# A change to a kernel

A Trainium2 kernel in Tile. Each change is traced through the code before it is run; then its result is given, and at the end why.

## The inputs

From the reference program:

~~~python
D_MODEL = 1024
BATCH = 1
SEQ = 512
DEPTH = 1
CHUNK = 64
Q_BLOCK = 128
EPS = 1e-6
ROPE_THETA = 10000.0
MLA_HEADS = 8
MLA_Q_RANK = 384
MLA_KV_RANK = 256
MLA_NOPE = 64
MLA_ROPE = 32
MLA_V = 64
GLA_HEADS = 4
GLA_DK = 64
GLA_DV = 128
GLA_GATE_RANK = 16
GLA_TAU = 16.0
N_BRANCH = 2
PEER_HEADS = 8
PEER_NKEYS = 128
PEER_HALF = 128
PEER_TOPK = 16
PEER_BLOCK = 128
PEER_EXPERTS = PEER_NKEYS * PEER_NKEYS
IN_SIZES = (MLA_Q_RANK, MLA_KV_RANK, MLA_ROPE, GLA_HEADS * GLA_DK, GLA_HEADS * GLA_DK, GLA_HEADS * GLA_DV, GLA_GATE_RANK, GLA_HEADS * GLA_DV, N_BRANCH * D_MODEL)
IN_WIDTH = sum(IN_SIZES)
kernel_name = 'hybrid_mla_gla_peer_block'
_drawn_inputs = setup_inputs
def setup_inputs(seed: int = 0) -> dict:
    key = jax.random.key(seed)
    ks = jax.random.split(key, 24)
    L, D = DEPTH, D_MODEL
    f32 = jnp.float32
    def nrm(k, shape, fan_in):
        return jax.random.normal(k, shape, f32) * (fan_in ** -0.5)
    def gain(k, shape):
        return 1.0 + 0.01 * jax.random.normal(k, shape, f32)
    x = jax.random.normal(ks[0], (BATCH, SEQ, D), f32)
    offset = jax.random.randint(ks[1], (BATCH, 1), 0, 4096, dtype=jnp.int32)
    positions = offset + jnp.arange(SEQ, dtype=jnp.int32)[None, :]
    return {
        'x': x,
        'positions': positions,
        'g_mix': gain(ks[2], (L, D)),
        'w_in': nrm(ks[3], (L, D, IN_WIDTH), D),
        'g_q_lat': gain(ks[4], (L, MLA_Q_RANK)),
        'w_qb': nrm(ks[5], (L, MLA_Q_RANK, MLA_HEADS * (MLA_NOPE + MLA_ROPE)), MLA_Q_RANK),
        'g_kv_lat': gain(ks[6], (L, MLA_KV_RANK)),
        'w_kvb': nrm(ks[7], (L, MLA_KV_RANK, MLA_HEADS * (MLA_NOPE + MLA_V)), MLA_KV_RANK),
        'w_a2': nrm(ks[8], (L, GLA_GATE_RANK, GLA_HEADS * GLA_DK), GLA_GATE_RANK),
        'b_a2': 0.1 * jax.random.normal(ks[9], (L, GLA_HEADS * GLA_DK), f32),
        'g_gla': gain(ks[10], (L, GLA_HEADS, GLA_DV)),
        'w_branch_a': nrm(ks[11], (L, MLA_HEADS * MLA_V, D), MLA_HEADS * MLA_V),
        'w_branch_b': nrm(ks[12], (L, GLA_HEADS * GLA_DV, D), GLA_HEADS * GLA_DV),
        'w_out': nrm(ks[13], (L, D, D), D),
        'g_ffn': gain(ks[14], (L, D)),
        'w_peer_q': nrm(ks[15], (L, D, PEER_HEADS * 2 * PEER_HALF), D),
        'peer_sub_keys': nrm(ks[16], (L, PEER_HEADS, 2, PEER_NKEYS, PEER_HALF), PEER_HALF),
        'peer_u': nrm(ks[17], (L, PEER_EXPERTS, D), D),
        'peer_v': nrm(ks[18], (L, PEER_EXPERTS, D), PEER_HEADS * PEER_TOPK),
        'g_final': gain(ks[19], (D,)),
    }
def setup_inputs(seed=0):
    import zlib
    import numpy as np
    out = dict(_drawn_inputs(seed))
    spreads = {}
    factors = {'g_mix': 7.426,
     'g_q_lat': 35.08,
     'g_kv_lat': 38.502,
     'b_a2': 3.729,
     'g_gla': 44.556,
     'g_ffn': 64.0,
     'g_final': 32.226}
    for name, (base, spread) in spreads.items():
        noise = np.random.default_rng([zlib.crc32(name.encode()), seed]).standard_normal(out[name].shape)
        drawn = base * np.exp(spread * noise) if base else spread * noise
        out[name] = jnp.asarray(drawn.astype(out[name].dtype))
    for name, factor in factors.items():
        out[name] = (out[name] * factor).astype(out[name].dtype)
    return out
~~~

## The kernel

This version passes the check below. Parts that the changes do not touch are left out, as marked.

~~~python
import math
from contextlib import ExitStack
import numpy as np
import concourse.bass as bass
import concourse.tile as tile
from concourse import mybir
from concourse._compat import with_exitstack
F32 = mybir.dt.float32
F32R = mybir.dt.float32r
BF = mybir.dt.bfloat16
F16 = mybir.dt.float16
I32 = mybir.dt.int32
U32 = mybir.dt.uint32
AF = mybir.ActivationFunctionType
OP = mybir.AluOpType
AX = mybir.AxisListType
PSUM = bass.MemoryType.PSUM
DRAM = bass.MemoryType.DRAM
D = 1024
T = 512
NC_D = D // 128
CHUNK = 64
EPS = 1e-6
QR, KVR, NOPE, ROPE, HV = 384, 256, 64, 32, 64
MH = 8
GH, GDK, GDV, GRANK, TAU = 4, 64, 128, 16, 16.0
PH, NK, TOPK = 8, 128, 16
NEG = -3.0e38
NA = 5
NF = 5
XAT = 120
VH, VL = 4, 3
CB = 4
VB = 4
PSH = ()
P15 = 8
AMID = (13, 15)
G1, GO = 0.125, 0.5
LEAD = 3000.0
GX, LAG = 3, 1
K1, K2 = (1, 3), (2, 7)
XB = 3
WB = 3
NGATE = 10
EARLY = list(range(16 - NGATE, 16))
FILL = (8, 1, 3)
FS, FV = (0, 0, 0, 0), (0, 2, 0, 2)
GT = 128
ND = T - GT
GC = 0.125
GBUF = 4
LEAVE = 8
BEFORE = 3
INV_FREQ = [float.fromhex(s) for s in (
# ... lines 55 to 58 left out
PAIRS = [TOPK // (a + 1) for a in range(TOPK)]
OFFS = [sum(PAIRS[:a]) for a in range(TOPK)]
NCAND = sum(PAIRS)
C_ID, C_IOTA = 0, 128
C_IND, C_INVF, C_SGN, C_STEP = 256, 258, 259, 260
C_GMIX, C_GQ, C_GKV, C_GGLA, C_GFFN = 276, 284, 287, 289, 293
NCONST = 301
def _consts():
    c = np.zeros((128, C_GMIX), np.float32)
    c[:, C_ID:C_ID + 128] = np.eye(128, dtype=np.float32)
    j = np.arange(128)
    c[:, C_IOTA:C_IOTA + 128] = j[None, :]
    c[:, C_IND] = j < CHUNK
    c[:, C_IND + 1] = j >= CHUNK
    c[:, C_INVF] = np.array(INV_FREQ, np.float32)[j % 16]
    c[:, C_SGN] = np.where(j % 32 < 16, -1.0, 1.0)
    c[:, C_STEP:C_STEP + TOPK] = [0] + PAIRS[:-1]
    return c
def _chunk_mask():
    j = np.arange(128)
    return ((j[:, None] > j[None, :]) & (j[:, None] // CHUNK == j[None, :] // CHUNK)).astype(np.float32)
def layout(x, positions, g_mix, w_in, g_q_lat, w_qb, g_kv_lat, w_kvb, w_a2, b_a2, g_gla, w_branch_a,
           w_branch_b, w_out, g_ffn, w_peer_q, peer_sub_keys, peer_u, peer_v, g_final):
    a = {}
    ct = np.ascontiguousarray
    def col(v):
        return ct(v.reshape(-1, 128).T)
# ... lines 86 to 104 left out
    kv = w_kvb[0].reshape(2, 128, MH, 128)
    a["wk"] = ct(kv[..., :64].reshape(2, 128, 4, 128).transpose(1, 2, 0, 3))
    a["wv"] = ct(kv[..., 64:].reshape(2, 128, 512).transpose(1, 0, 2))
    a["wa2"] = np.concatenate([w_a2[0], b_a2], axis=0)
    wa = w_branch_a[0].reshape(4, 128, 8, 128).transpose(2, 1, 0, 3)
    wb = w_branch_b[0].reshape(4, 128, 8, 128).transpose(2, 1, 0, 3)
    a["wab"] = ct(np.concatenate([wa, wb], axis=2))
    a["wo"] = ct(w_out[0].reshape(NC_D, 128, 8, 128).transpose(2, 1, 0, 3))
    a["wpq"] = ct(w_peer_q[0].reshape(NC_D, 128, 16, 128).transpose(2, 1, 0, 3))
    a["keys"] = ct(peer_sub_keys[0].reshape(16, 128, 128).transpose(2, 0, 1))
    a["u"] = ct(peer_u[0].reshape(128, 128, NC_D, 128).transpose(0, 3, 2, 1))
    a["uv"] = np.concatenate([peer_u[0], peer_v[0]], axis=1)
    a["v"] = ct(peer_v[0].reshape(128, 128, D))
    return a
def _free(x):
    n = 1
    for d in list(x.shape)[1:]:
        n *= d
    return n
class Metered:
    def __init__(self, engine, cost):
        self._engine, self._cost, self.ns = engine, cost, 0.0
    def __getattr__(self, name):
        f = getattr(self._engine, name)
        if not callable(f):
            return f
        def call(*args, **kw):
            self.ns += self._cost(name, args, kw)
            return f(*args, **kw)
        return call
def _dve_ns(name, args, kw):
    aps = [x for x in list(args) + list(kw.values()) if hasattr(x, "shape")]
    if not aps or name == "dma_start":
        return 0.0
    n = max(_free(x) for x in aps)
    short = all(x.dtype == F16 for x in aps if _free(x) == n)
    if name in ("tensor_tensor", "tensor_add") and short:
        n /= 2
    if name in ("tensor_scalar", "tensor_copy"):
        n /= 4 if short else 2
    return 110.0 + 1.13 * n
def _pe_ns(name, args, kw):
    if name == "transpose":
        return 112.0
    if name != "matmul":
        return 0.0
    out, w = args[0], args[1]
    n = _free(out)
    if w.dtype == F32:
        return 2 * max(112.0, n / 1.2 + 4)
    if w.dtype == F16:
        return n / 2.4 + 4.0
    return max(107.0, n / 2.4) + 13.0
@with_exitstack
def body(ctx, tc, a, out):
    nc = tc.nc
    pe, act, dve, pool, sp = (Metered(nc.tensor, _pe_ns), nc.scalar, Metered(nc.vector, _dve_ns), nc.gpsimd, nc.sync)
    ctx.enter_context(tc.manual_schedule())
    sb = ctx.enter_context(tc.tile_pool(name="sb", bufs=1))
    dr = ctx.enter_context(tc.tile_pool(name="dr", bufs=1, space=DRAM))
    ps = ctx.enter_context(tc.tile_pool(name="ps", bufs=1, space=PSUM))
    NT = T // 128
    cst = sb.tile([128, NCONST], F32, name="cst")
    ones = sb.tile([128, 128], F32, name="ones")
    ident = cst[:, C_ID:C_ID + 128]
    def cc(i, n=1):
        return cst[:, i:i + n]
    queue, raws, ready = [], {}, {}
    pos_of = {}
    state = {"loaded": 0, "split": 0}
    def want(key, src, n, view):
        pos_of[key] = len(queue)
        queue.append((key, src, n, view))
    def load_one():
        i = state["loaded"]
        if i < len(queue):
            raw = sb.tile([128, 1024], F32, name="raw", bufs=3)
            sp.dma_start(raw[:, :queue[i][2]], queue[i][1])
            raws[i] = raw
            state["loaded"] += 1
    half = []
    lo_home = [pool]
    def split_hi():
        i = state["split"]
        key, _, n, view = queue[i]
        raw = raws.pop(i)
        hi = sb.tile([128, 1024], F32R, name="whi", bufs=WB)
        lo = sb.tile([128, 1024], F32R, name="wlo", bufs=WB)
        act.activation(hi[:, :n], raw[:, :n], AF.Copy)
        half.append((key, n, view, raw, hi, lo))
        state["split"] += 1
    def split_lo(lo_eng=None):
        key, n, view, raw, hi, lo = half.pop(0)
        (lo_eng or lo_home[0]).tensor_tensor(lo[:, :n], raw[:, :n], hi[:, :n], op=OP.subtract)
        ready[key] = (view(hi[:, :n]), view(lo[:, :n]))
        load_one()
    def split_one(lo_eng=None):
        split_hi()
        split_lo(lo_eng)
    later = []
    def run(n=1000):
        for _ in range(n):
            if later:
                later.pop(0)()
    def weights(key):
        while half:
            split_lo()
        while state["split"] < min(pos_of[key] + 2, len(queue)):
            split_one()
        run(1)
        return ready.pop(key)
    def v8(x):
        return x.rearrange("p (c m) -> p c m", m=128)
    def w1(mt):
        want(("w1", mt), a["w1"][mt].rearrange("p c m -> p (c m)"), 1024, v8)
# ... lines 220 to 245 left out
    for e in range(len(AMID), 128):
        want(("u", e), a["u"][e].rearrange("p c m -> p (c m)"), 1024, v8)
    def mm3(out, w, x, first, last):
        pe.matmul(out, w[0], x[0], start=first, stop=False)
        pe.matmul(out, w[0], x[1], start=False, stop=False)
        pe.matmul(out, w[1], x[0], start=False, stop=last)
    def acc(out, ws, xs):
        n = len(ws)
        for i, (w, x) in enumerate(zip(ws, xs)):
            mm3(out, w, x, i == 0, i == n - 1)
    def pairs(hl, n):
        return [(hl[0][:, c], hl[1][:, c]) for c in range(n)]
    def pmm(name="pmm"):
        return ps.tile([128, T], F32, name=name, bufs=4 if name == "pmm" else 2)
    fx = ExitStack()
    fr = fx.enter_context(tc.tile_pool(name="fr", bufs=1))
    tp = [fr, 6]
    def tmp(dt=F32, n=T):
        return tp[0].tile([128, n], dt, name="tmp", bufs=tp[1])
    def split(hi, lo, src, lo_eng=None):
        act.activation(hi, src, AF.Copy)
        (lo_eng or dve).tensor_tensor(lo, src, hi, op=OP.subtract)
    def split_gain(dst, c, src, gain):
        act.activation(dst[0][:, c], src, AF.Copy, scale=gain)
        dve.scalar_tensor_tensor(dst[1][:, c], src, gain, dst[0][:, c], op0=OP.mult, op1=OP.subtract)
    def rstd(sq, n, r, defer=False):
        p = pmm("pst")
        pe.matmul(p, ones, sq, start=True, stop=True)
        ms = tmp()
        dve.tensor_scalar(ms, p, 1.0 / n, EPS, op0=OP.mult, op1=OP.add)
        def first():
            act.activation(r, ms, AF.Ln)
            act.activation(r, r, AF.Exp, scale=-0.5)
        def second():
            u = tmp()
            dve.scalar_tensor_tensor(u, r, -0.5, r, op0=OP.mult, op1=OP.mult)
            dve.tensor_tensor(u, u, ms, op=OP.mult)
            dve.scalar_tensor_tensor(r, u, 1.5, r, op0=OP.add, op1=OP.mult)
# ... lines 284 to 288 left out
    def squares(tiles):
        s = None
        for x in tiles:
            q = tmp()
            act.activation(q, x, AF.Square)
            if s is None:
                s = q
            else:
                dve.tensor_tensor(s, s, q, op=OP.add)
        return s
    xT = fr.tile([128, NC_D, T], F32, name="x16")
# ... lines 300 to 307 left out
    wa2 = fr.tile([GRANK + 1, GH * GDK], F32, name="wa2")
    pool.dma_start(wa2, a["wa2"])
    tri = fr.tile([128, 128], F32, name="tri")
    pool.dma_start(tri, a["tri"])
    pool.memset(ones, 1.0)
    h = [sb.tile([128, NC_D, T], F32R, name="act_hi"), sb.tile([128, NC_D, T], F32R, name="act_lo")]
    hx = pairs(h, NC_D)
    ssx = fr.tile([128, T], F32, name="rB", bufs=2)
# ... lines 316 to 318 left out
    def input_square(c):
        q = tmp() if c else ssx
        act.activation(q, xT[:, c], AF.Square)
        if c:
            dve.tensor_tensor(ssx, ssx, q, op=OP.add)
    later += [lambda c=c: [input_square(2 * c), input_square(2 * c + 1)] for c in range(4)]
    def further(key):
        if not half and state["split"] <= min(pos_of[key] + 2, len(queue) - 1):
            split_hi()
    def proj(key, xs=None, bank="pmm"):
        w = weights(key)
        p = pmm(bank)
        acc(p if key[0] != "u" else p[:, GT:], pairs(w, NC_D), xs or hx)
        if key[0] != "u":
            further(key)
        return p
    qlt = [fr.tile([128, 3, T], F32, name="t1"), fr.tile([128, 2, T], F32, name="t2")]
    ql = [qlt[0][:, i] for i in range(3)] + [qlt[1][:, i] for i in range(2)]
    rX = sb.tile([128, T], F32, name="r2")
    cosT = fr.tile([128, T], F32, name="cosT")
    sinT = fr.tile([128, T], F32, name="sinT")
    def rope_tables():
        pool.dma_start(posi, bass.AP(tensor=a["pos"].tensor, offset=a["pos"].offset, ap=[[0, 128], [1, T]]))
        two_pi = 2.0 * math.pi
        c1 = round(two_pi * 2 ** 9) / 2 ** 9
# ... lines 344 to 348 left out
        dve.tensor_scalar(ang, ang, cc(C_INVF), None, op0=OP.mult)
# ... lines 350 to 358 left out
        dve.tensor_scalar(sinT, ang, cc(C_SGN), None, op0=OP.mult)
        dve.scalar_tensor_tensor(ang, ang, -1.0, ang, op0=OP.mult, op1=OP.max)
        dve.tensor_scalar(cosT, ang, -1.0, math.pi / 2, op0=OP.mult, op1=OP.add)
        def sines():
            act.activation(sinT, sinT, AF.Sin)
            act.activation(cosT, cosT, AF.Sin)
# ... lines 365 to 379 left out
    for tt in range(NT):
        pe.matmul(rc[:, tt:tt + 1], rX[0:1, tt * 128:(tt + 1) * 128], ones[0:1, 0:1], start=True, stop=True)
    rcol = fr.tile([128, NT], F32, name="rcol")
    dve.tensor_copy(rcol, rc[:, :NT])
    lrT = fr.tile([128, T], F32, name="lrT")
# ... lines 385 to 394 left out
    la = sb.tile([128, NT, 256], F32, name="la")
    z = sb.tile([128, NT, 256], F32, name="kd")
    pv = [pmm() for _ in range(NT)]
    pk = [pmm("pk") for _ in range(2)]
    gv = fr.tile([128, NT, 512], F32, name="t6")
    kT = fr.tile([128, MH, T], F32, name="big2")
    for c in range(NC_D):
# ... lines 402 to 404 left out
        for tt in range(NT):
# ... lines 406 to 412 left out
        if c == 2:
            rq = fr.tile([128, T], F32, name="rB", bufs=2)
            rkv = fr.tile([128, T], F32, name="rB", bufs=2)
            qn = [fr.tile([128, 3, T], F32R, name="t3"), fr.tile([128, 3, T], F32R, name="t4")]
            knt = fr.tile([128, 4, T], F32R, name="t5")
            kn = [knt[:, 0:2], knt[:, 2:4]]
            def latent_norm(i):
                d, k, r, gcol = (qn, i, rq, C_GQ + i) if i < 3 else (kn, i - 3, rkv, C_GKV + i - 3)
                t = tmp()
                dve.scalar_tensor_tensor(t, ql[i], cc(gcol), r, op0=OP.mult, op1=OP.mult)
                split(d[0][:, k], d[1][:, k], t, dve)
# ... lines 424 to 433 left out
    for tt in range(NT):
# ... lines 435 to 437 left out
    act.activation(z, z, AF.Exp, scale=-1.0)
    act.activation(z, z, AF.Ln, bias=1.0)
    dve.scalar_tensor_tensor(la, z, -1.0 / TAU, la, op0=OP.mult, op1=OP.add)
    sgq = fr.tile([128, 6, T], F32, name="x16")
    sg, gq = sgq[:, 0:4], sgq[:, 4:6]
    kd = sb.tile([128, NT, 256], F32, name="kd")
    dec = fr.tile([128, 16], F32, name="dec")
# ... lines 445 to 447 left out
    for tt in range(NT):
# ... lines 449 to 456 left out
        for tt in range(NT):
# ... lines 458 to 465 left out
    st = fr.tile([128, 8, 2, 128], F32, name="t2")
    def gla_state(c):
        tt, r = c // 2, (c % 2) * 64
# ... lines 469 to 480 left out
    yb32 = fr.tile([128, 4, T], F32, name="t1")
    gsqs = []
    def gla_out(hd):
        if not gsqs:
            gsqs.append(fr.tile([128, 4, T], F32, name="t3"))
        gsq = gsqs[0]
        hp, s = divmod(hd, 2)
        p = pmm("pk")
        for c in range(8):
            pe.matmul(p[:, c * 64:c * 64 + 64], st[s * 64:s * 64 + 64, c, hp], gq[s * 64:s * 64 + 64, hp, c * 64:c * 64 + 64],
                      start=True, stop=True)
        act.activation(gsq[:, hd], p, AF.Square)
        dve.scalar_tensor_tensor(yb32[:, hd], p, cc(C_GGLA + hd), sg[:, hd], op0=OP.mult, op1=OP.mult)
    rg = {}
    def gla_norm(heads):
        gsq = gsqs[0]
        for hd in heads:
            rg[hd] = fr.tile([128, T], F32, name="rB", bufs=2)
        for hd in heads:
            p = pmm("pst")
            pe.matmul(p, ones, gsq[:, hd], start=True, stop=True)
            dve.tensor_scalar(gsq[:, hd], p, 1.0 / GDV, EPS, op0=OP.mult, op1=OP.add)
        for hd in heads:
            act.activation(rg[hd], gsq[:, hd], AF.Ln)
        for hd in heads:
            act.activation(rg[hd], rg[hd], AF.Exp, scale=-0.5)
    def gla_scale(hd):
        r = rg[hd]
        u = tmp()
        dve.scalar_tensor_tensor(u, r, -0.5, r, op0=OP.mult, op1=OP.mult)
        pool.tensor_tensor(u, u, gsqs[0][:, hd], op=OP.mult)
        later.append(lambda: gla_scaled(hd, u))
    def gla_scaled(hd, u):
        r = rg[hd]
        dve.scalar_tensor_tensor(r, u, 1.5, r, op0=OP.add, op1=OP.mult)
        pool.tensor_tensor(yb32[:, hd], yb32[:, hd], r, op=OP.mult)
    between = [lambda c=c: gla_state(c) for c in range(8)] + [lambda hd=hd: gla_out(hd) for hd in range(4)]
    qT = fr.tile([128, MH, T], F32, name="big1")
# ... lines 519 to 557 left out
    vt = fr.tile([128, NT, 512], F32, name="t7")
    for tt in range(NT):
        ts = slice(tt * 128, (tt + 1) * 128)
# ... lines 561 to 566 left out
    scale = (NOPE + ROPE) ** -0.5
    ya32 = fr.tile([128, 4, T], F32, name="t2")
    both = fr.tile([128, 2 * NT, T], F32, name="x16")
    probs = {}
    po = [None]
    def scores(hd):
        pr = both[:, (hd % 2) * NT:(hd % 2 + 1) * NT]
        st4 = fr.tile([128, 16], F32, name="stat", bufs=3)
# ... lines 575 to 585 left out
    gated = dr.tile([16, 128, T], F32, name="gated")
# ... lines 587 to 603 left out
    def piece(n):
        for _ in range(n):
            next(gates, None)
    def fill(n):
        while half:
            split_lo()
        while gpend:
            i, p = gpend.pop(0)
            t = tmp()
            dve.tensor_tensor(t, p, rX, op=OP.mult)
            sp.dma_start(gated[i], t)
        piece(n)
    scores(0)
    def normalise(hd):
        pr, st4 = probs[hd]
        dve.reciprocal(st4[:, 12:16], st4[:, 8:12])
        for i in range(NT):
            n = (i + 1) * 128
            dve.tensor_scalar(pr[:, i, :n], pr[:, i, :n], st4[:, 12 + i:13 + i], None, op0=OP.mult)
    def values(hd):
        pr, _ = probs.pop(hd)
# ... lines 625 to 627 left out
        pt = fr.tile([128, NT, T], F32, name="t5" if hd % 2 else "t6")
# ... lines 629 to 644 left out
    for hd in range(MH):
# ... lines 646 to 648 left out
        if hd in (0, 2):
# ... lines 650 to 654 left out
        if hd in (1, 3):
            gla_scale(hd - 1)
        fill(FILL[2])
        if hd == 4:
            run()
            yb = [fr.tile([128, 4, T], F32R, name="t3"), fr.tile([128, 4, T], F32R, name="t4")]
# ... lines 661 to 669 left out
    for _ in gates:
        fill(0)
    fill(0)
    ya = [fr.tile([128, 4, T], F32R, name="t5"), fr.tile([128, 4, T], F32R, name="t6")]
    for c in range(4):
        split(ya[0][:, c], ya[1][:, c], ya32[:, c], dve)
    mg = [fr.tile([128, NC_D, T], F32R, name="big1"), fr.tile([128, NC_D, T], F32R, name="big2")]
    x2 = fr.tile([128, NC_D, T], F32, name="x16")
    sp.dma_start(x2, a["xT"])
    gin = {}
    def gate_load(i):
        if i in EARLY:
            gin[i] = tmp()
            sp.dma_start(gin[i], gated[i])
# ... lines 684 to 707 left out
    h2 = [[fr.tile([128, 4, T], F32R, name=n) for n in ("t3", "t4")], [fr.tile([128, 4, T], F32R, name=n) for n in ("t5", "t6")]]
    h2x = [(h2[0][c // 4][:, c % 4], h2[1][c // 4][:, c % 4]) for c in range(NC_D)]
    ss = fr.tile([128, T], F32, name="rB", bufs=2)
    mgx = pairs(mg, NC_D)
    for mt in range(8):
        p = proj(("wo", mt), mgx)
        dve.tensor_tensor(x2[:, mt], x2[:, mt], p, op=OP.add)
        act.activation(h2x[mt][0], x2[:, mt], AF.Copy, scale=cc(C_GFFN + mt))
        dve.scalar_tensor_tensor(h2x[mt][1], x2[:, mt], cc(C_GFFN + mt), h2x[mt][0], op0=OP.mult, op1=OP.subtract)
        if mt == 0:
            act.activation(ss, x2[:, mt], AF.Square)
        else:
            q = tmp()
            act.activation(q, x2[:, mt], AF.Square)
            dve.tensor_tensor(ss, ss, q, op=OP.add)
    r2 = sb.tile([128, T], F32, name="r2")
    hn = [sb.tile([128, NC_D, T], F32R, name="act_hi"), sb.tile([128, NC_D, T], F32R, name="act_lo")]
    h2d = [(hn[0][:, c, GT:], hn[1][:, c, GT:]) for c in range(NC_D)]
    def normed(c):
        q = tmp()
        dve.scalar_tensor_tensor(q[:, GT:], x2[:, c, GT:], cc(C_GFFN + c), r2[:, GT:], op0=OP.mult, op1=OP.mult)
        split(h2d[c][0], h2d[c][1], q[:, GT:], pool)
    x2d = dr.tile([128, NC_D, ND], F32, name="x2d")
    sp.dma_start(x2d, x2[:, :, GT:])
    srt = sb.tile([128, NT, 16, TOPK], F32, name="la")
    idx = sb.tile([128, NT, 16, TOPK], U32, name="kd")
    keys = fr.tile([128, 16, 128], F32, name="t7")
    sp.dma_start(keys, a["keys"])
    qq = {}
    def product_keys(mt):
        sc = pmm("pk")
        q = qq.pop(mt)
        for tt in range(NT):
            ts = slice(tt * 128, (tt + 1) * 128)
            pe.matmul(sc[:, ts], q[:, ts], keys[:, mt], start=True, stop=True)
        for tt in range(NT):
# ... lines 744 to 751 left out
    hd = dr.tile([2, 128, D], F32, name="hd")
    ht = [fr.tile([128, D], F32, name=n) for n in ("t2", "big2")]
    dg = fr.tile([128, NC_D, 128], F32, name="t1")
    for c in range(NC_D):
        pool.tensor_tensor(dg[:, c], ident, cc(C_GFFN + c).to_broadcast([128, 128]), op=OP.mult)
    r2c = sb.tile([128, NT], F32, name="r2c")
    def columns_of():
        rc = pmm("pst")
        for tt in range(NT):
            pe.matmul(rc[:, tt:tt + 1], r2[0:1, tt * 128:(tt + 1) * 128], ones[0:1, 0:1], start=True, stop=True)
        act.activation(r2c, rc[:, :NT], AF.Copy)
    def rows_of(i):
        ph = pmm("pst")
        for c in range(4):
            pe.matmul(ph[:, c * 128:(c + 1) * 128], x2[:, 4 * i + c, :GT], dg[:, 4 * i + c], start=True, stop=True)
        act.activation(ht[0][:, i * 512:(i + 1) * 512], ph, AF.Copy, scale=r2c[:, 0:1])
        if i:
            sp.dma_start(hd[0], ht[0])
    def plain_rows_of(i):
        ph = pmm("pst")
        for c in range(4):
            pe.transpose(ph[:, c * 128:(c + 1) * 128], x2[:, 4 * i + c, :GT], ident)
        act.activation(ht[1][:, i * 512:(i + 1) * 512], ph, AF.Copy)
        if i:
            sp.dma_start(hd[1], ht[1])
    aside = [columns_of] + [lambda i=i: rows_of(i) for i in range(2)] + [lambda i=i: plain_rows_of(i) for i in range(2)]
    ups = iter(range(128))
    pend = []
    def up():
        e = next(ups, None)
        if e is not None:
            pend.append((e, proj(("u", e), h2d, "pk")))
    def pieces():
        while True:
            e = next(ups, None)
            if e is None:
                return
            while half:
                split_lo()
            while ("u", e) not in ready:
                split_one()
            w = ready.pop(("u", e))
            p = pmm()
            for c, (x, y) in enumerate(zip(pairs(w, NC_D), h2d)):
                mm3(p[:, GT:], x, y, c == 0, c == NC_D - 1)
                if c == NC_D - 1:
                    pend.append((e, p))
                yield e, c
    todo = pieces()
    left = [128]
    def some(n):
        for _ in range(n):
            if left[0]:
                e, c = next(todo)
                if c == 2 and state["split"] <= pos_of["u", e] + 2:
                    split_hi()
                if c == NC_D - 1:
                    left[0] -= 1
    place = []
    NB = [128]
    gad = dr.tile([NB[0], 128, ND], F32, name="gad")
    def up_out(keep=0):
        while len(pend) > keep:
            e, p = pend.pop(0)
            if not place:
                g = tmp(n=ND)
            elif e < NB[0]:
                g = place[0].tile([128, ND], F32, name="gx", bufs=GX)
            else:
                g = ga[e] = dn.tile([128, ND], F32, name="gf", bufs=NF)
            act.activation(g, p[:, GT:], AF.Gelu)
            if e < NB[0]:
                act.dma_start(gad[e], g)
    for mt in range(16):
        if mt in AMID:
            some(NC_D)
            up_out()
        p = proj(("wpq", mt), h2x)
        if 3 <= mt < 3 + NC_D:
            normed(mt - 3)
        if mt > 2 and aside:
            aside.pop(0)()
        if mt == 0:
            rstd(ss, D, r2, defer=True)
# ... lines 836 to 843 left out
    for _ in range(2):
# ... lines 845 to 850 left out
    for tt in range(NT):
        dve.tensor_scalar(srt[:, tt], srt[:, tt], r2c[:, tt:tt + 1], None, op0=OP.mult)
    fx.close()
    pa = ax.enter_context(tc.tile_pool(name="pa", bufs=1))
    place.append(pa)
    gp = pa
    hrep, gout = (gp.tile([128, D], F32, name=n) for n in ("hrep", "gout"))
    sp.dma_start(hrep, hd[0])
    sp.dma_start(gout, hd[1])
    gidx = gp.tile([128, 128], I32, name="gidx")
    ggat = gp.tile([128, 128], F32, name="ggat")
    gact = gp.tile([128, 128], F32, name="gact")
    gsteps = [129]
    def gather():
        rows = {}
        def fetch(n):
            if n < 128:
                rows[n] = gp.tile([128, 2 * D], F32, name="rows", bufs=GBUF)
                pool.indirect_dma_start(out=rows[n], out_offset=None, in_=a["uv"],
                                        in_offset=bass.IndirectOffsetOnAxis(ap=gidx[:, n:n + 1], axis=0))
        for n in range(GBUF - 2):
            fetch(n)
        yield
        for n in range(129):
            gsteps[0] -= 1
            if n < 128:
                fetch(n + GBUF - 2)
                r, g = rows[n][:, :D], gact[:, n:n + 1]
                dve.scalar_tensor_tensor(r, r, 1.0, hrep, op0=OP.mult, op1=OP.mult, accum_out=g)
                act.activation(g, g, AF.Gelu)
                act.activation(g, g, AF.Copy, scale=ggat[:, n:n + 1])
            if n:
                dve.scalar_tensor_tensor(gout, rows.pop(n - 1)[:, D:], gact[:, n - 1:n], gout, op0=OP.mult, op1=OP.add)
            yield
    gathering = gather()
    owed = [0.0]
    def gathered(n):
        owed[0] += n
        while owed[0] >= 1.0:
            owed[0] -= 1.0
            next(gathering, None)
    rx = ExitStack()
    pr = rx.enter_context(tc.tile_pool(name="pr", bufs=1))
    NS = PH * TOPK
    i1T, i2T, gh, gl = [pr.tile([128, ND], F16, name=n) for n in ("i1T", "i2T", "gh", "gl")]
    TB = 32
    EG = 4
    gd = dr.tile([128 // EG, 128, T // TB, EG * TB], F32, name="gd")
    GS = 2.0 ** 15
    def route(tt):
        s4 = srt[:, tt].rearrange("p (h s) k -> p h s k", s=2)
        fi = pr.tile([128, 16, TOPK], F16, name="fi")
        dve.tensor_copy(fi, idx[:, tt])
        fi = fi.rearrange("p (h s) k -> p h s k", s=2)
        kx = pr.tile([128, 3, TOPK, PH, TOPK], F16, name="kx")
        d1 = pr.tile([128, PH, TOPK], F16, name="d1")
        dve.tensor_copy(d1[:, :, 0:1], fi[:, :, 0, 0:1])
        dve.tensor_tensor(d1[:, :, 1:], fi[:, :, 0, 1:], fi[:, :, 0, :15], op=OP.subtract)
        spread_k = [128, TOPK, PH, TOPK]
        cand = pr.tile([128, PH, NCAND], F32, name="cand")
# ... lines 911 to 916 left out
        best = pr.tile([128, PH, TOPK], F32, name="best")
        pos = pr.tile([128, PH, TOPK], U32, name="pos")
        ge = pr.tile([128, TOPK, NS], F16, name="ge")
# ... lines 920 to 939 left out
        g = pr.tile([128, PH, TOPK], F32, name="gate")
        sm = pr.tile([128, 2, PH], F32, name="gsum")
        dve.tensor_tensor(g, best, best[:, :, 0:1].to_broadcast([128, PH, TOPK]), op=OP.subtract)
        act.activation(g, g, AF.Exp)
        pf = pr.tile([128, NS], F16, name="pf")
# ... lines 945 to 947 left out
        e1 = pr.tile([128, NS], F32, name="e1")
        e2 = pr.tile([128, NS], F32, name="e2")
        cb = pr.tile([128, NS], F16, name="cb")
# ... lines 951 to 972 left out
        while n > 1:
            dve.tensor_tensor(m2[:, :n], m2[:, :n], m2[:, n:2 * n], op=OP.add)
            n //= 2
        yield
        dve.tensor_tensor(e2, m2[:, 0], m2[:, 1], op=OP.add)
        for _ in range(6):
            yield
        if tt == 0:
            dve.scalar_tensor_tensor(e1, e1, float(NK), e2, op0=OP.mult, op1=OP.add)
            dve.tensor_copy(gidx, e1)
            dve.tensor_copy(ggat, g.rearrange("p h k -> p (h k)"))
            return
        ts = slice(tt * 128 - GT, (tt + 1) * 128 - GT)
        p = pmm()
        for i, x in enumerate((e1, e2, g.rearrange("p h k -> p (h k)"))):
            pe.transpose(p[:, i * 128:(i + 1) * 128], x, ident)
        act.activation(i1T[:, ts], p[:, :128], AF.Copy)
        act.activation(i2T[:, ts], p[:, 128:256], AF.Copy)
        act.activation(gh[:, ts], p[:, 256:384], AF.Copy, scale=GS)
        dve.scalar_tensor_tensor(gl[:, ts], p[:, 256:384], GS, gh[:, ts], op0=OP.mult, op1=OP.subtract)
    SPT = TB // 8
    gst, hot = {}, {}
    def onehot(o):
        full = [128, 4, 128, 2]
        it = iota[:, None].to_broadcast(full)
        t0 = 8 * o - GT
        def col(x):
            return x[:, t0:t0 + 8].rearrange("p (g t) -> p g t", t=2)[:, :, None, :].to_broadcast(full)
        e1, e2, eh, el = [pr.tile([128, 4, 128, 2], F16, name=n, bufs=b) for n, b in (("x1", XB), ("x2", 1), ("xh", XB), ("xl", XB))]
        dve.tensor_tensor(e2, it, col(i2T), op=OP.is_equal)
        (pool if o % 4 in PSH else dve).tensor_tensor(el, e2, col(gl), op=OP.mult)
        dve.tensor_tensor(eh, e2, col(gh), op=OP.mult)
        dve.tensor_tensor(e1, it, col(i1T), op=OP.is_equal)
        hot[o] = e1, eh, el
    def spread(o):
        tb, k = divmod(o, SPT)
        if k == 0:
            gst[tb] = pr.tile([128, 128, TB], F32, name="gs", bufs=2)
        gs = gst[tb]
        e1, eh, el = hot.pop(o)
        for q in range(2):
            p = ps.tile([128, 4, 128], F32, name="pst" if q else "pk", bufs=2)
            for i in range(4):
                g, t = 2 * q + i // 2, i % 2
                pe.matmul(p[:, i], eh[:, g, :, t], e1[:, g, :, t], start=True, stop=False)
                pe.matmul(p[:, i], el[:, g, :, t], e1[:, g, :, t], start=False, stop=True)
            act.activation(gs[:, :, 8 * k + 4 * q:8 * k + 4 * q + 4], p.rearrange("p t i -> p i t"), AF.Copy,
                           scale=1.0 / GS)
        if k == SPT - 1:
            parts = 4 if tb == T // TB - 1 else 1
            n = 128 // parts
            for i in range(parts):
                act.dma_start(gd[i * n // EG:(i + 1) * n // EG, :, tb].rearrange("g p x -> p g x"),
                              gs[:, i * n:(i + 1) * n].rearrange("p (g j) t -> p g (j t)", j=EG))
    up_out()
    split_hi()
    iota = pr.tile([128, 128, 2], F16, name="iota")
    act.activation(iota, cc(C_IOTA, 128)[:, :, None].to_broadcast([128, 128, 2]), AF.Copy)
    step = pr.tile([128, TOPK, NS], F16, name="step")
    act.activation(step, cc(C_STEP, TOPK)[:, :, None].to_broadcast([128, TOPK, NS]), AF.Copy)
    begun = pe.ns - LEAD, dve.ns
    def fill():
        while left[0] and pe.ns - begun[0] < dve.ns - begun[1]:
            some(1)
            while half:
                split_lo()
            up_out(LAG)
    for tt in range(GT // 128 + 1):
        for _ in route(tt):
            if tt:
                gathered(G1)
            fill()
    rt, due = None, 0.0
    O0, NO = GT // 8, T // 8
    for o in range(O0, NO + 1):
        if o < NO:
            if o == O0 or o % 16 == 0:
                for _ in rt or ():
                    fill()
                rt = route(o // 16 + 1) if o // 16 + 1 < NT else None
                rate = 24.0 / (min(16, 16 - o % 16) - 1)
            onehot(o)
            fill()
            due += rate
            while due >= 1.0:
                due -= 1.0
                if rt and next(rt, 1):
                    rt = None
                fill()
        if o > O0:
            spread(o - 1)
        gathered(GO)
        fill()
    rx.close()
    dn = ax.enter_context(tc.tile_pool(name="dn", bufs=1))
    NG = 128 // EG
    NTB = ND // TB
    NBK = ND // 128
    ga = {}
    vst, vraw, gts, cs = {}, {}, {}, {}
    rest = -(128 - left[0] + LEAVE) % EG
    NB[0] = 128 - left[0] + LEAVE + rest
# ... lines 1075 to 1087 left out
    def v_load(queue=sp):
        n = vpos[0]
        if n < 128:
            vraw[n] = dn.tile([128, D], F32, name="vraw", bufs=VB)
            queue.dma_start(vraw[n], a["v"][order[n]])
            vpos[0] += 1
    def v_hi(n):
        if n < 128:
            hi = dn.tile([128, D], F32R, name="vhi", bufs=VH)
            act.activation(hi, vraw[n], AF.Copy)
            vst[n] = hi, None
    def v_lo(n):
        if n < 128:
            lo = dn.tile([128, D], F32R, name="vlo", bufs=VL)
            dve.tensor_tensor(lo, vraw.pop(n), vst[n][0], op=OP.subtract)
            vst[n] = vst[n][0], lo
            v_load()
    def g_load(n, queue=sp):
        if n < NG:
            gts[n] = dn.tile([128, NTB, EG, TB], F32, name="gt", bufs=2)
            queue.dma_start(gts[n], gd[seq[n], :, GT // TB:].rearrange("p b (j t) -> p b j t", j=EG))
    def weigh(n):
        if n < 128:
            e = order[n]
            x3 = ga[e].rearrange("p (b t) -> p b t", t=TB)
            dve.tensor_tensor(x3, x3, gts[n // EG][:, :, n % EG], op=OP.mult)
            if n % EG == EG - 1:
                g_load(n // EG + 2)
    def c_hi(n):
        if n < 128:
            hi = dn.tile([128, ND], F32R, name="chi", bufs=CB)
            act.activation(hi, ga[order[n]], AF.Copy)
            cs[n] = hi, None
    def c_lo(n):
        if n < 128:
            lo = dn.tile([128, ND], F32R, name="clo", bufs=VL)
            dve.tensor_tensor(lo, ga.pop(order[n]), cs[n][0], op=OP.subtract)
            cs[n] = cs[n][0], lo
            used.add(order[n])
    def refill(queue=sp):
        while made[0] < len(kept) and (made[0] < NA or kept[made[0] - NA] in used):
            e = kept[made[0]]
            ga[e] = dn.tile([128, ND], F32, name="ga", bufs=NA)
            queue.dma_start(ga[e], gad[e])
            made[0] += 1
    def ups_due(n):
        wanted = sum(e >= NB[0] for e in order[:n])
        k = 0
        while made[1] + k < len(fresh) and (made[1] + k < NF or fresh[made[1] + k - NF] in used) and (
                k < 1 or made[1] + k < wanted):
            k += 1
        return k
    def trail(n):
        while left[0] > n:
            some(NC_D)
            while half:
                split_lo()
            gathered(GC)
            up_out()
    sums = {}
    def products(n, b, d):
        hi, lo = (x[:, b * 128:(b + 1) * 128] for x in cs[n])
        vh, vl = (x[:, d * 512:(d + 1) * 512] for x in vst[n])
        if n == 0:
            sums[b, d] = pmm("pmm" if b < 2 else "pst")
        p = sums[b, d]
        pe.matmul(p, hi, vh, start=n == 0, stop=False, skip_group_check=True)
        pe.matmul(p, lo, vh, start=False, stop=False, skip_group_check=True)
        pe.matmul(p, hi, vl, start=False, stop=n == 127, skip_group_check=True)
    def down(n):
        for b in range(NBK):
            for d in range(2):
                products(n, b, d)
    trail(LEAVE + rest - 1)
    for _ in range(VB):
# ... lines 1163 to 1178 left out
    for _ in range(2):
# ... lines 1180 to 1183 left out
    fin = dn.tile([128, 4, 8], F32, name="fin")
    def finish(row, halves):
        f = fin[:, row]
        o = gp.tile([128, 2 * D], F32, name="rows", bufs=GBUF)[:, :D]
# ... lines 1188 to 1201 left out
    ENDS = 2
    AHEAD = 8
    for n in range(128 - ENDS):
# ... lines 1205 to 1216 left out
        if n == XAT:
            x2v = [sb.tile([128, 1024], F32, name="raw", bufs=3).rearrange("p (c t) -> p c t", t=128) for _ in range(NBK)]
            for b in range(NBK):
                sp.dma_start(x2v[b], x2d[:, :, b * 128:(b + 1) * 128])
        if n == XAT + 3:
            gfin = dn.tile([128, D], F32, name="vraw", bufs=VB)
# ... lines 1223 to 1230 left out
    for _ in gathering:
# ... lines 1232 to 1242 left out
_INS = ['x', 'positions', 'g_mix', 'w_in', 'g_q_lat', 'w_qb', 'g_kv_lat', 'w_kvb', 'w_a2', 'b_a2', 'g_gla', 'w_branch_a',
        'w_branch_b', 'w_out', 'g_ffn', 'w_peer_q', 'peer_sub_keys', 'peer_u', 'peer_v', 'g_final']
def kernel(**inputs):
# ... lines 1246 to 1249 left out
    aps = {n: nc.dram_tensor(f"in_{n}", v.shape, mybir.dt.from_np(v.dtype), kind="ExternalInput").ap()
           for n, v in arrays.items()}
    out = nc.dram_tensor("out_t", (T, D), F32, kind="ExternalOutput").ap()
# ... lines 1253 to 1258 left out
~~~

## The check

Each version is built for the chip and then run in the instruction-level simulator with its race detector on. The run must end, and the outputs must be finite and agree with the reference within bounds. A version can fail by a data race, a semaphore race, a deadlock, NaN or inf, wrong values, a read of memory that it has not written, or a refusal by the build. The simulator fills memory that was never written with NaN and refuses most reads of bytes that still belong to an earlier tile. Tile gives a tile its slot at its first write; tiles of one tag take their slots in the order in which the code first writes them, while other ready work may be reordered; a deadlock over slots is found when the kernel is built. The race detector takes semaphore waits and drains, with what follows from them, as order. Queue order serves between TensorE's matmuls and transposes, except in the row-tile case below; on another engine it does not order a compute instruction's write after an earlier compute instruction's read, whatever the distance. It also counts as data races, when nothing orders them, two engines on one PSUM bank and 32-partition quadrant, reads included; two matmuls from different row tiles of one tiling mode into one bank and quadrant; and two Pool instructions in which different Q7 cores both read or both write the same 16 partitions, the cores being counted from each operand's start partition. A wait on an engine's compute instruction covers its earlier compute instructions. Most reads of SBUF or PSUM bytes last written under another tensor's name are refused, padding included.

## Change 1, to the kernel above

~~~diff
--- before.py
+++ after.py
@@ -35,7 +35,7 @@
 PSH = ()
 P15 = 8
 AMID = (13, 15)
-G1, GO = 0.125, 0.5
+GO = 0.9
 LEAD = 3000.0
 GX, LAG = 3, 1
 K1, K2 = (1, 3), (2, 7)
@@ -47,6 +47,8 @@
 FS, FV = (0, 0, 0, 0), (0, 2, 0, 2)
 GT = 128
 ND = T - GT
+GU = 32
+GD = GT + GU
 GC = 0.125
 GBUF = 4
 LEAVE = 8
@@ -113,6 +115,7 @@
     a["wpq"] = ct(w_peer_q[0].reshape(NC_D, 128, 16, 128).transpose(2, 1, 0, 3))
     a["keys"] = ct(peer_sub_keys[0].reshape(16, 128, 128).transpose(2, 0, 1))
     a["u"] = ct(peer_u[0].reshape(128, 128, NC_D, 128).transpose(0, 3, 2, 1))
+    a["ur"] = ct(peer_u[0])
     a["uv"] = np.concatenate([peer_u[0], peer_v[0]], axis=1)
     a["v"] = ct(peer_v[0].reshape(128, 128, D))
     return a
@@ -328,7 +331,7 @@
     def proj(key, xs=None, bank="pmm"):
         w = weights(key)
         p = pmm(bank)
-        acc(p if key[0] != "u" else p[:, GT:], pairs(w, NC_D), xs or hx)
+        acc(p if key[0] != "u" else p[:, GD:], pairs(w, NC_D), xs or hx)
         if key[0] != "u":
             further(key)
         return p
@@ -722,11 +725,11 @@
             dve.tensor_tensor(ss, ss, q, op=OP.add)
     r2 = sb.tile([128, T], F32, name="r2")
     hn = [sb.tile([128, NC_D, T], F32R, name="act_hi"), sb.tile([128, NC_D, T], F32R, name="act_lo")]
-    h2d = [(hn[0][:, c, GT:], hn[1][:, c, GT:]) for c in range(NC_D)]
+    h2d = [(hn[0][:, c, GD:], hn[1][:, c, GD:]) for c in range(NC_D)]
     def normed(c):
         q = tmp()
-        dve.scalar_tensor_tensor(q[:, GT:], x2[:, c, GT:], cc(C_GFFN + c), r2[:, GT:], op0=OP.mult, op1=OP.mult)
-        split(h2d[c][0], h2d[c][1], q[:, GT:], pool)
+        dve.scalar_tensor_tensor(q[:, GD:], x2[:, c, GD:], cc(C_GFFN + c), r2[:, GD:], op0=OP.mult, op1=OP.mult)
+        split(h2d[c][0], h2d[c][1], q[:, GD:], pool)
     x2d = dr.tile([128, NC_D, ND], F32, name="x2d")
     sp.dma_start(x2d, x2[:, :, GT:])
     srt = sb.tile([128, NT, 16, TOPK], F32, name="la")
@@ -774,7 +777,17 @@
         act.activation(ht[1][:, i * 512:(i + 1) * 512], ph, AF.Copy)
         if i:
             sp.dma_start(hd[1], ht[1])
-    aside = [columns_of] + [lambda i=i: rows_of(i) for i in range(2)] + [lambda i=i: plain_rows_of(i) for i in range(2)]
+    hu = dr.tile([GU, D], F32, name="hu")
+    hut = fr.tile([128, D], F32, name="t2")
+    def u_rows_of(i):
+        ph = pmm("pst")
+        for c in range(4):
+            pe.matmul(ph[0:GU, c * 128:(c + 1) * 128], x2[:, 4 * i + c, GT:GD], dg[:, 4 * i + c], start=True, stop=True)
+        act.activation(hut[0:GU, i * 512:(i + 1) * 512], ph[0:GU], AF.Copy, scale=r2c[0:GU, 1:2])
+        if i:
+            sp.dma_start(hu, hut[0:GU])
+    aside = [columns_of] + [lambda i=i: rows_of(i) for i in range(2)] + [lambda i=i: plain_rows_of(i) for i in range(2)] \
+        + [lambda i=i: u_rows_of(i) for i in range(2)]
     ups = iter(range(128))
     pend = []
     def up():
@@ -793,7 +806,7 @@
             w = ready.pop(("u", e))
             p = pmm()
             for c, (x, y) in enumerate(zip(pairs(w, NC_D), h2d)):
-                mm3(p[:, GT:], x, y, c == 0, c == NC_D - 1)
+                mm3(p[:, GD:], x, y, c == 0, c == NC_D - 1)
                 if c == NC_D - 1:
                     pend.append((e, p))
                 yield e, c
@@ -809,7 +822,7 @@
                     left[0] -= 1
     place = []
     NB = [128]
-    gad = dr.tile([NB[0], 128, ND], F32, name="gad")
+    gad = dr.tile([NB[0], 128, ND - GU], F32, name="gad")
     def up_out(keep=0):
         while len(pend) > keep:
             e, p = pend.pop(0)
@@ -819,9 +832,9 @@
                 g = place[0].tile([128, ND], F32, name="gx", bufs=GX)
             else:
                 g = ga[e] = dn.tile([128, ND], F32, name="gf", bufs=NF)
-            act.activation(g, p[:, GT:], AF.Gelu)
+            act.activation(g[:, GU:], p[:, GD:], AF.Gelu)
             if e < NB[0]:
-                act.dma_start(gad[e], g)
+                act.dma_start(gad[e], g[:, GU:])
     for mt in range(16):
         if mt in AMID:
             some(NC_D)
@@ -856,12 +869,46 @@
     gp = pa
     hrep, gout = (gp.tile([128, D], F32, name=n) for n in ("hrep", "gout"))
     sp.dma_start(hrep, hd[0])
-    sp.dma_start(gout, hd[1])
+    for i in range(4):
+        sp.dma_start(gout[i * GU:(i + 1) * GU], hu)
     gidx = gp.tile([128, 128], I32, name="gidx")
     ggat = gp.tile([128, 128], F32, name="ggat")
     gact = gp.tile([128, 128], F32, name="gact")
-    gsteps = [129]
+    gsteps = [GU // 2 + 129]
+    def gather_u():
+        rows = {}
+        def fetch(n):
+            if n < GU // 2:
+                rows[n] = gp.tile([128, 2 * D], F32, name="rows", bufs=GBUF)
+                for i in range(2):
+                    pool.indirect_dma_start(out=rows[n][:, i * D:(i + 1) * D], out_offset=None, in_=a["ur"],
+                                            in_offset=bass.IndirectOffsetOnAxis(ap=ulist[0][:, 2 * n + i:2 * n + i + 1], axis=0))
+        for n in range(GBUF - 1):
+            fetch(n)
+        yield
+        for n in range(GU // 2):
+            gsteps[0] -= 1
+            r = rows.pop(n)
+            for i in range(2):
+                x = r[:, i * D:(i + 1) * D]
+                dve.scalar_tensor_tensor(x, x, 1.0, gout, op0=OP.mult, op1=OP.mult, accum_out=ulist[1][:, 2 * n + i:2 * n + i + 1])
+            fetch(n + GBUF - 1)
+            yield
+        _, ua, gu, au = ulist
+        act.activation(ua, ua, AF.Gelu)
+        for i in range(4):
+            pool.dma_start(au[0:GU, i * GU:(i + 1) * GU], ua[i * GU:(i + 1) * GU])
+        pool.dma_start(gout, hd[1])
+        yield
+        yield
+        dve.tensor_tensor(gu[0:GU], gu[0:GU], au[0:GU], op=OP.mult)
+        yield
+        p = pmm()
+        pe.transpose(p[:, 0:GU], gu[0:GU], ident[0:GU, 0:GU])
+        act.activation(gh[:, 0:GU], p[:, 0:GU], AF.Copy, scale=GS)
+        dve.scalar_tensor_tensor(gl[:, 0:GU], p[:, 0:GU], GS, gh[:, 0:GU], op0=OP.mult, op1=OP.subtract)
     def gather():
+        yield from gather_u()
         rows = {}
         def fetch(n):
             if n < 128:
@@ -897,6 +944,8 @@
     EG = 4
     gd = dr.tile([128 // EG, 128, T // TB, EG * TB], F32, name="gd")
     GS = 2.0 ** 15
+    ulist = [pr.tile([128, 128 // 4], I32, name="uidx"), pr.tile([128, 128 // 4], F32, name="uact"),
+             pr.tile([128, 128], F32, name="ugat"), pr.tile([128, 128], F32, name="uall")]
     def route(tt):
         s4 = srt[:, tt].rearrange("p (h s) k -> p h s k", s=2)
         fi = pr.tile([128, 16, TOPK], F16, name="fi")
@@ -982,14 +1031,25 @@
             dve.tensor_copy(gidx, e1)
             dve.tensor_copy(ggat, g.rearrange("p h k -> p (h k)"))
             return
+        u = 0
+        if tt == 1:
+            u = GU
+            x, xi = (y.rearrange("p h k -> p (h k)")[0:GU] for y in (best, pos))
+            xi = xi.bitcast(I32)
+            dve.scalar_tensor_tensor(x, e1[0:GU], float(NK), e2[0:GU], op0=OP.mult, op1=OP.add)
+            dve.tensor_copy(xi, x)
+            dve.tensor_copy(ulist[2][0:GU], g.rearrange("p h k -> p (h k)")[0:GU])
+            for i in range(4):
+                pool.dma_start(ulist[0][i * GU:(i + 1) * GU], xi[:, i * GU:(i + 1) * GU])
         ts = slice(tt * 128 - GT, (tt + 1) * 128 - GT)
+        tg = slice(tt * 128 - GT + u, (tt + 1) * 128 - GT)
         p = pmm()
         for i, x in enumerate((e1, e2, g.rearrange("p h k -> p (h k)"))):
             pe.transpose(p[:, i * 128:(i + 1) * 128], x, ident)
         act.activation(i1T[:, ts], p[:, :128], AF.Copy)
         act.activation(i2T[:, ts], p[:, 128:256], AF.Copy)
-        act.activation(gh[:, ts], p[:, 256:384], AF.Copy, scale=GS)
-        dve.scalar_tensor_tensor(gl[:, ts], p[:, 256:384], GS, gh[:, ts], op0=OP.mult, op1=OP.subtract)
+        act.activation(gh[:, tg], p[:, 256 + u:384], AF.Copy, scale=GS)
+        dve.scalar_tensor_tensor(gl[:, tg], p[:, 256 + u:384], GS, gh[:, tg], op0=OP.mult, op1=OP.subtract)
     SPT = TB // 8
     gst, hot = {}, {}
     def onehot(o):
@@ -1019,7 +1079,7 @@
             act.activation(gs[:, :, 8 * k + 4 * q:8 * k + 4 * q + 4], p.rearrange("p t i -> p i t"), AF.Copy,
                            scale=1.0 / GS)
         if k == SPT - 1:
-            parts = 4 if tb == T // TB - 1 else 1
+            parts = 4 if tb == GT // TB else 1
             n = 128 // parts
             for i in range(parts):
                 act.dma_start(gd[i * n // EG:(i + 1) * n // EG, :, tb].rearrange("g p x -> p g x"),
@@ -1039,18 +1099,18 @@
             up_out(LAG)
     for tt in range(GT // 128 + 1):
         for _ in route(tt):
-            if tt:
-                gathered(G1)
             fill()
     rt, due = None, 0.0
-    O0, NO = GT // 8, T // 8
-    for o in range(O0, NO + 1):
-        if o < NO:
-            if o == O0 or o % 16 == 0:
+    turn = list(range(GD // 8, T // 8)) + list(range(GT // 8, GD // 8))
+    for i, o in enumerate(turn + [None]):
+        if o is not None:
+            if o >= GD // 8 and (i == 0 or o % 16 == 0):
                 for _ in rt or ():
                     fill()
                 rt = route(o // 16 + 1) if o // 16 + 1 < NT else None
                 rate = 24.0 / (min(16, 16 - o % 16) - 1)
+            if o == GT // 8:
+                assert gsteps[0] < 128
             onehot(o)
             fill()
             due += rate
@@ -1059,8 +1119,8 @@
                 if rt and next(rt, 1):
                     rt = None
                 fill()
-        if o > O0:
-            spread(o - 1)
+        if i:
+            spread(turn[i - 1])
         gathered(GO)
         fill()
     rx.close()
@@ -1109,8 +1169,9 @@
     def weigh(n):
         if n < 128:
             e = order[n]
-            x3 = ga[e].rearrange("p (b t) -> p b t", t=TB)
-            dve.tensor_tensor(x3, x3, gts[n // EG][:, :, n % EG], op=OP.mult)
+            x3 = ga[e][:, GU:].rearrange("p (b t) -> p b t", t=TB)
+            act.activation(ga[e][:, :GU], gts[n // EG][:, 0, n % EG], AF.Copy)
+            dve.tensor_tensor(x3, x3, gts[n // EG][:, GU // TB:, n % EG], op=OP.mult)
             if n % EG == EG - 1:
                 g_load(n // EG + 2)
     def c_hi(n):
@@ -1128,7 +1189,7 @@
         while made[0] < len(kept) and (made[0] < NA or kept[made[0] - NA] in used):
             e = kept[made[0]]
             ga[e] = dn.tile([128, ND], F32, name="ga", bufs=NA)
-            queue.dma_start(ga[e], gad[e])
+            queue.dma_start(ga[e][:, GU:], gad[e])
             made[0] += 1
     def ups_due(n):
         wanted = sum(e >= NB[0] for e in order[:n])
~~~

### Trace

1. Diff in order.
- Constants: G1 goes, GO becomes 0.9, GU=32, GD=160.
- layout: new DRAM input `ur` (peer_u rows).
- proj, `h2d`, `normed`, `pieces`: token columns now start at 160 instead of 128.
- `hu` [32,1024] in DRAM, `hut` in tag t2, `u_rows_of` in "pst" banks; two more entries in `aside`.
- `gad` becomes 352 wide; `up_out` writes and stores `g[:, 32:]`.
- `gout` first takes `hu` four times; gsteps 145; `gather_u` uses rows, ulist, a pmm bank, gh, gl.
- `ulist`: four tiles in pr.
- route(1) builds expert numbers in best/pos and leaves gh/gl columns 0..31 out.
- The spread's split store moves to tb 4; the onehot order becomes `turn`.
- weigh copies 32 columns from gts; refill loads `[:, GU:]`.

2. Does `hut` collide with `ht[0]` in t2? aside runs from mt=3: columns_of, rows_of 0 and 1, plain rows 0 and 1, then u rows at mt 8 and 9. 13 pops serve 7 entries. `ht[0]`'s last reader is the store to hd[0] at rows_of(1), before hut's first write, so the slot turns over in order. t2 already held [128,4,512] F32, so 4 KiB fits. The matmul has K=128, M=32, N=128 at PSUM partitions 0..31; the copy scale `r2c[0:GU, 1:2]` is the rstd of tokens 128..159. Closed.

3. Are unwritten columns read? `g[:, :32]` of the gelu tile is never written by up_out, and the store takes only `g[:, GU:]`. In the down phase refill or up_out fills 32.., and weigh's `act.activation(ga[e][:, :GU], gts[n // EG][:, 0, n % EG], AF.Copy)` fills 0..31 before c_hi reads all 384. gts block 0 is tb 4, tokens 128..159; blocks 1..11 match x3 of 352 columns. PSUM `p[:, GD:]` is exactly what the matmuls wrote. Closed.

4. Loop order. turn is 20..63 then 16..19, 48 items. i=0, o=20: route(2), rate 24/11; o=32 drains any rest of it and starts route(3); o=48 starts none. o=20 reads columns 32..39, written by `tg` = 32..127 in route(1). o=16 reads 0..7 of gh and gl, which only gather_u writes. tb runs 5..15, then 4, four onehots each, and TB=32=GU, so no gs tile is split. The final None spreads 19. Indices close.

5. Does the assert at o=16 hold? 44 calls at 0.9 give about 39 nexts. The first fetches, 2..17 take n=0..15 (gsteps 129), 18 to 20 do gelu, an idle yield and the product, 21 transposes and enters gather, 22 gives 128, 23 gives 127. 39 exceeds 23, so the assert holds and gh is written before the read at o=16, and before rx.close. The first next comes after route(1) ended, so ulist[0] and ulist[2] are written.

6. rows slots: three fetched, then one popped and one fetched per step, at most 4 tiles alive for 4 slots; the fetch follows the reads of the popped tile. Closed. In pmm, the piece under way, the pending ones and the new p fit four slots with LAG 1. gout is reloaded from hd[1] after the last dot product read it; Tile orders that by tile history.

7. Mapping. uidx partition 32i+t, column m holds slot 32i+m of token t. gout partition 32i+t holds the normed row of token 128+t. The dot lands in uact[32i+t, m]; au[t, 32i+m] gets it back. Gate row t times au row t, then the transpose of [32,128] with ident[0:32,0:32] gives [128,32]. Shapes and mapping agree. Expert numbers stay below 16384, exact in fp32. Engines: the PSUM accesses are by PE, ACT and DVE, the gathers are on Pool. `bitcast(I32)` of a U32 view keeps size.

8. What range now enters gh? The changed line is `act.activation(gh[:, 0:GU], p[:, 0:GU], AF.Copy, scale=GS)` with gh F16 and `GS = 2.0 ** 15`. Formerly the value was a gate: `g` is exp(best minus its maximum), with a normalisation in lines left out. For a gate of at most 1, 32768 stays under F16's largest 65504. Now the value is gate times gelu(u·h). F16 holds it only up to about 2.0.

9. How large is u·h? hu is x2 times g_ffn times rstd: `dg` carries C_GFFN, `r2c` the rstd. setup_inputs multiplies g_ffn by 64, so h has rms near 64. peer_u has fan_in 1024, so a row's norm is near 1 and u·h has a spread near 64. About half are positive and gelu passes those through, tens in size. The largest of 16 normalised gates is at least 1/16, and with query and key scores of spread tens it is usually far more. Even at 1/16, any u·h above 32 exceeds 2.0, about three in ten; there are 32 × 8 token-heads. Overflow is thus certain for this draw, many times.

10. Does a line rescue it? gl is `p * GS - gh`, also F16: with gh = inf it becomes -inf. No clamp or smaller scale is printed; the 1/GS comes only in spread, after the F16 tiles. In onehot at o=16..19, `dve.tensor_tensor(eh, e2, col(gh), op=OP.mult)` multiplies a one-hot, mostly 0, by inf: 0·inf is NaN. The matmul sums over 128 slots, so the token's whole column block is NaN, gs goes to gd, weigh copies it to ga, and the down products carry it to the output rows of those tokens. The Trainium skill does not say that the write conversion to F16 saturates; if it did, the residual would saturate too and the result would be finite and wrong.

11. Space: pr grows by 128+128+512+512 bytes a partition. The new ACT copy in weigh and the DVE multiply write disjoint columns, both tracked.

12. Forecast: order, slots and the assert look closed. The certain fault is the F16 overflow of gate times gelu at scale 2^15, giving inf and then NaN. A saturating conversion (wrong values) or a build refusal is less likely.

Verdict before the run: it produces NaN or inf (chance of passing: 5 in 100).

### Result

The version produced NaN or inf.

~~~text
NonfiniteError: gh_4232 has 168 nonfinite elements, 4.1015625%
~~~

## Trying a fix

Step 8 found it: the message's 168 of 4096 elements (4.1015625%) match gh[:, 0:GU], 128 by 32. These columns need a scale below 65504 over the largest gate times gelu, and spread must divide by the same scale.

~~~diff
--- before.py
+++ after.py
@@ -906,6 +906,6 @@
         p = pmm()
         pe.transpose(p[:, 0:GU], gu[0:GU], ident[0:GU, 0:GU])
-        act.activation(gh[:, 0:GU], p[:, 0:GU], AF.Copy, scale=GS)
-        dve.scalar_tensor_tensor(gl[:, 0:GU], p[:, 0:GU], GS, gh[:, 0:GU], op0=OP.mult, op1=OP.subtract)
+        act.activation(gh[:, 0:GU], p[:, 0:GU], AF.Copy, scale=GSU)
+        dve.scalar_tensor_tensor(gl[:, 0:GU], p[:, 0:GU], GSU, gh[:, 0:GU], op0=OP.mult, op1=OP.subtract)
     def gather():
         yield from gather_u()
@@ -944,5 +944,5 @@
     EG = 4
     gd = dr.tile([128 // EG, 128, T // TB, EG * TB], F32, name="gd")
-    GS = 2.0 ** 15
+    GS, GSU = 2.0 ** 15, 2.0 ** 7
     ulist = [pr.tile([128, 128 // 4], I32, name="uidx"), pr.tile([128, 128 // 4], F32, name="uact"),
              pr.tile([128, 128], F32, name="ugat"), pr.tile([128, 128], F32, name="uall")]
@@ -1078,5 +1078,5 @@
                 pe.matmul(p[:, i], el[:, g, :, t], e1[:, g, :, t], start=False, stop=True)
             act.activation(gs[:, :, 8 * k + 4 * q:8 * k + 4 * q + 4], p.rearrange("p t i -> p i t"), AF.Copy,
-                           scale=1.0 / GS)
+                           scale=1.0 / (GS if o >= GD // 8 else GSU))
         if k == SPT - 1:
             parts = 4 if tb == GT // TB else 1
~~~

At 2^7 F16 holds gate times gelu up to about 511, eight times the spread of 64; gh and gl together still keep about 22 bits. Onehots 16 to 19 read exactly columns 0..31, so each spread divides by one scale. No tile, wait or instruction is added. The remaining risk is a second fault in the new path, such as a race or wrong values, that the stop at gh_4232 hid. Chance of passing: 84 in 100.

The patched version passed the check.

The pass confirms that the overflow was the only fault the check finds; the patched version was not run on a chip. The patch cures it: `spread` divides by the scale applied. No overlap is given up, but products above about 511 would overflow again. The forecast's "about 22 bits" fails for small products, whose `gl` is subnormal. The factor could also be restored in `weigh`'s copy, as `scale=256.0`.

## Why change 1 failed

The deciding rule is the finite range of F16, general arithmetic. What protected these lines before the change was the kind of value: a softmax gate of at most 1, though its normalisation is partly left out.

A chip would be harmed too (not run): the conversion gives inf, or, if it saturates, wrong values once a product exceeds about 4.0.

The trace in hindsight. Steps 8 and 9 decided it, and both hold. The counts recompute: 44 calls at 0.9 giving 39 nexts, `gsteps` at 127 on the 23rd, blocks 1 to 11 of 12.

Step 10 is too broad in "the residual would saturate too": under saturation `gl` takes the excess up to another 65504, so products between 2.0 and about 4.0 would survive. Only above that does it fail.

The first result settles step 10's doubt for the simulator: the conversion does not saturate, and the run was stopped at `gh`. The NaN spread through `eh` and the matmul was not run. Step 9 gives the score spread without deriving it, and its bound of 1/16 rests on the left-out normalisation. The patched version's pass bears out the closed verdicts on order, slots and the assert as far as the check tests them.

To carry over. When a change feeds a new quantity into a fixed-scale F16 split, bound that quantity from the input factors, multiply by the scale and compare the product with 65504. A range that was safe for gates at most 1 need not hold for gate times activation.
